# A change to a kernel

A Trainium2 kernel in raw Bass. Each change is traced through the code before it is run; then its result is given, and at the end why.

## The inputs

From the reference program:

~~~python
D_MODEL = 1024
BATCH = 1
SEQ = 512
DEPTH = 2
HG_HEADS = 4
HG_DIM = 128
HG_WIDTH = HG_HEADS * HG_DIM
HG_CHUNK = 64
NSA_HEADS = 8
NSA_KV_HEADS = 2
NSA_GROUP = NSA_HEADS // NSA_KV_HEADS
NSA_DIM = 64
NSA_WIDTH = NSA_HEADS * NSA_DIM
NSA_KV_WIDTH = NSA_KV_HEADS * NSA_DIM
CMP_LEN = 32
CMP_STRIDE = 16
CMP_HIDDEN = 256
SLC_LEN = 64
SLC_TOP = 16
SLC_QBLOCK = 32
WINDOW = 512
SWA_QBLOCK = 128
N_BRANCH = 3
MIX_WIDTH = HG_WIDTH + NSA_WIDTH
D_FF = ((8 * D_MODEL + 3 * 256 - 1) // (3 * 256)) * 256
ROPE_THETA = 10000.0
RMS_EPS = 1e-6
NEG = -1e30
FORCED_SCORE = 1e9
IN_SPLITS = (HG_WIDTH, HG_WIDTH, HG_WIDTH, HG_WIDTH, NSA_WIDTH,
             NSA_KV_WIDTH, NSA_KV_WIDTH, NSA_KV_WIDTH, NSA_KV_WIDTH, NSA_KV_WIDTH, NSA_KV_WIDTH,
             NSA_HEADS * N_BRANCH)
IN_WIDTH = sum(IN_SPLITS)
IN_SPLIT_POINTS = tuple(int(v) for v in np.cumsum(IN_SPLITS)[:-1])
DEPTH_2 = 1
HEAD_DIM = 64
FOX_HEADS = 8
FOX_WIDTH = FOX_HEADS * HEAD_DIM
DIFF_HEADS = 4
def setup_inputs(seed=0):
    out = dict(first_inputs(seed))
    for name, value in second_inputs(seed + 1).items():
        if name != "x":
            out[name + "_2"] = value
    return out
def setup_inputs(seed=0):
    import zlib
    import numpy as np
    out = dict(_drawn_inputs(seed))
    spreads = {}
    factors = {'hg_lb_logits': 5.621,
     'q_gain': 4.261,
     'k_gain': 4.115,
     'cmp_pe_k': 3.168,
     'g_mix_2': 3.455,
     'b_fgate_2': 4.58,
     'lambda_q2_2': 3.255,
     'lambda_k2_2': 8.0,
     'g_diff_sub_2': 7.875,
     'g_cross_2': 8.0,
     'g_mem_2': 8.0,
     'g_ffn_2': 2.915,
     'b_group_2': 8.0,
     'b_expert_2': 8.0,
     'g_final_2': 2.757}
    for name, (base, spread) in spreads.items():
        noise = np.random.default_rng([zlib.crc32(name.encode()), seed]).standard_normal(out[name].shape)
        drawn = base * np.exp(spread * noise) if base else spread * noise
        out[name] = __import__('jax').numpy.asarray(drawn.astype(out[name].dtype))
    for name, factor in factors.items():
        out[name] = (out[name] * factor).astype(out[name].dtype)
    return out
~~~

## The kernel

This version passes the check below. Parts that the changes do not touch are left out, as marked.

~~~python
from contextlib import ExitStack
import numpy as np
import concourse.bass as bass
from concourse import mybir
F32 = mybir.dt.float32
F32R = mybir.dt.float32r
BF16 = mybir.dt.bfloat16
I32 = mybir.dt.int32
ALU = mybir.AluOpType
ACT = mybir.ActivationFunctionType
AX = mybir.AxisListType
P = 128
# ... lines 13 to 18 left out
CMP_N = (T - 32) // 16 + 1
# ... lines 20 to 33 left out
T_WO = 34
T_FFI = 42
T_FFO = 86
T_LAYER = 108
B_FQ, B_FK, B_FV, B_DQ, B_DK, B_DV, B_GA, B_CK, B_CV = 0, 4, 8, 12, 16, 20, 24, 40, 42
B_AB, B_WO, B_CQ, B_CO, B_TILES = 44, 52, 60, 62, 64
NTILES = DEPTH * T_LAYER + B_TILES
# ... lines 41 to 46 stand in the diff
OVB = OVER + 1
NBLK = NEXP + OVB + 2
EMPTY = 8192.0
K_ONES, K_BEFORE, K_TID = (2 + QT) * P, (3 + QT) * P, (4 + QT) * P
K_GRAM = K_TID + 8
TWO_PI = 2 * np.pi
ROPES = 7
EV = dict(
# ... lines 55 to 61 left out
    f=4, ln=4, kd=4, kqexp=4, ediff=4, eexp=4, e=4, gram=16, at=16, qk=4,
# ... lines 63 to 74 left out
def build(nc, ring_w, xT_in, cols_in, misc_in, tabs_in, masks_in, par_in, sel_in, pos_in, memT_in, gfin_in,
          w_gate, w_up, w_down, hm_dram, y_dram, out):
    ctx = ExitStack()
    with ctx:
        def sb(name, shape, dt=F32):
            return ctx.enter_context(nc.sbuf_tensor(name, shape, dt))
        PS = ctx.enter_context(nc.psum_tensor("PS", [P, 8, 512], F32))
        xT = sb("xT", [P, KO, T])
# ... lines 83 to 86 left out
        xraw = sb("xraw", [P, 2 * KO * T])
# ... lines 88 to 90 left out
        ring = sb("ring", [P, RING, 1024])
        whi, = aliased(F32R, ("whi", [P, 2, 1024]))
        whi_f = sb("whi_f", [P, 2, 1024])
        wsm = sb("wsm", [P, 2, 7 * 24 + P], F32R)
        cols = sb("cols", [P, DEPTH, NCOL])
        lcol = sb("lcol", [P, NCOL])
        misc_all = sb("misc_all", [P, DEPTH, MISC])
        misc = sb("misc", [P, MISC])
# ... lines 99 to 105 stand in the diff
        lnb = sb("lnb", [P, T])
        cos, sin = tabs[:, 0:T], tabs[:, T:2 * T]
        ones_d, ones_h, ones_64, rotm, ident = (mats[:, i * P:i * P + P] for i in range(5))
        valid0 = mats[:, 5 * P:5 * P + 1]
        ident_b = maskb[:, 0:P]
        causal_b = maskb[:, P:2 * P]
        arena_r, = aliased(F32R, ("arena_r", [P, ARENA]))
        arena = sb("arena", [P, ARENA])
        def at_(off, *shape):
            n = int(np.prod(shape))
            assert off + n <= ARENA, (off, n)
            v = arena[:, off:off + n]
            if len(shape) == 2:
                v = v.rearrange("p (a b) -> p a b", b=shape[1])
            elif len(shape) == 3:
                v = v.rearrange("p (a b c) -> p a b c", b=shape[1], c=shape[2])
            elif len(shape) == 4:
                v = v.rearrange("p (a b c d) -> p a b c d", b=shape[1], c=shape[2], d=shape[3])
            return v
        kT = at_(3584, 4, T)
        qT = at_(5632, 4, T)
        mixT = at_(3584, 8, T)
# ... lines 128 to 134 stand in the diff
        VC = at_(19968, 2, 4, 64)
        E = at_(0, LEVELS, T)
        craw = at_(18944, 2, T)
        keT = at_(7680, 3, 4, P)
        Sst = at_(7680 + 1536, 4, P)
        qst = [[arena_r[:, 1024 * j + T * g:1024 * j + T * g + T] if j < 3 else xl[:, g, :] for g in range(2)]
# ... lines 141 to 147 left out
        act = at_(0, FFC, T)
        sqe = at_(0, KO, T)
        sq8 = at_(12288, KO, T)
        fq, fk, fv = at_(0, 4, T), at_(2048, 4, T), at_(4096, 4, T)
        dq, dk, dv = at_(6144, 4, T), at_(8192, 4, T), at_(10240, 4, T)
        sga = at_(12288, 16, T)
        msq = at_(16384, KO, MEM)
# ... lines 155 to 157 left out
        yg = [at_(1024 * i, D) for i in range(2 * QT)]
# ... lines 159 to 163 left out
        turned = PS[:, 0:2, :].rearrange("p c (a b) -> p (c a) b", b=P)
        sil, hid_tok = xn[TB:P, 2, :], xn[TB:P, 3, :]
        hT = [xn[:, 4, 4 * TB * u:4 * TB * u + 4 * TB].rearrange("p (a b) -> p a b", b=TB) for u in range(2)]
        memn = sb("memn", [P, KO, MEM])
        ftmp = sb("ftmp", [P, 2, T])
        ekb_r, = aliased(F32R, ("ekb_r", [P, 4, T]))
# ... lines 170 to 176 stand in the diff
        qgn = sb("qgn", [P, 4, T])
        first_down = (whi_f[:, :, :].rearrange("p a b -> p (a b)"), qgn[:, :, :].rearrange("p a b -> p (a b)"))
        qg, qnb = qgn[:, 0:2, :], qgn[:, 2:4, :]
        rrs = sb("rrs", [P, 2, T])
        rstd = rrs[:, 0, :]
        hsb = (rrs[:, 0, :], rrs[:, 1, :])
        Pr8 = (ftmp[:, 0, :], ftmp[:, 1, :], rrs[:, 1, :], qgn[:, 1, :], qgn[:, 3, :], rrs[:, 0, :], lnb, qgn[:, 0, :])
        PT4 = (sq2[:, 0, :], sq2[:, 1, :], gtmp[:, 0:T], gtmp[:, T:2 * T])
# ... lines 185 to 189 left out
        hid = sb("hid", [P, 2, 2, 62])
        kcr = sb("kcr", [P, 32])
        nmx = sb("nmx", [P, 4, 4])
        Lt = sb("Lt", [P, 2, 24])
        Rc = sb("Rc", [P, 24])
        gates = sb("gates", [P, QT, 24])
        lb = sb("lb", [P, DEPTH, 4])
        lbl = sb("lbl", [P, 8])
        lnl = sq2[:, 0, 0:P].rearrange("p (a b) -> p a b", b=64)
        sems = {k: ctx.enter_context(nc.semaphore(k)) for k in EV}
# ... lines 200 to 208 left out
        v_ch = ctx.enter_context(nc.semaphore("v_ch"))
# ... lines 210 to 212 left out
        sel = gtmp[:, :].rearrange("p (a b) -> p a b", b=P)
# ... lines 214 to 216 left out
        small = sb("small", [P, 16])
        cqT = gtmp[:, :].rearrange("p (a b) -> p a b", b=T)
# ... lines 219 to 226 left out
        pos = sb("pos", [P, 2, QT])
        wts = sb("wts", [P, 2, QT])
        slot8 = sb("slot8", [P, 3, 2 * QT])
        idxi = sb("idxi", [P, 2], I32)
        idyi = sb("idyi", [P, 2], I32)
# ... lines 232 to 234 left out
        ovi = sb("ovi", [P, 24], I32)
# ... lines 236 to 242 left out
        MS = {k: ctx.enter_context(nc.semaphore("m_" + k)) for k in (
# ... lines 244 to 246 left out
            "gm", "useD")}
        MS.update({k: [ctx.enter_context(nc.semaphore(f"m_{k}{u}")) for u in range(n)]
                   for k, n in (("xg", 2), ("wG", 4), ("wU", 4), ("wD", 4), ("wS", 2), ("yd", 2), ("yg", QT))})
        def lin(i, u, mult=1, c=0):
# ... lines 251 to 255 left out
        def blocks(eng, body, first, end):
            body(first // 2, 0, False, True)
            body(first // 2, 1, True, True)
            with eng.Fori(first // 2 + 1, end // 2 - 1) as i:
# ... lines 260 to 265 left out
        def nth(name, l, n):
            return l * EV[name] + (n + CREDIT.get(name, 0))
        NSA_BANKS = (0, 1, 7)
        NSA_QT = 18
        def nsa_items():
            items = []
            for qt in range(QT):
                q = slice(qt * P, qt * P + P)
                n = P * (qt + 1)
                bank = 5 + (qt + 1) % 2
                for br in range(2):
                    for h in (0, 4, 1, 5, 2, 6, 3, 7):
# ... lines 278 to 282 left out
                        items.append(dict(kind="full", qt=qt, n=n, sc=sc, nb=qt + 1, pv=pv, gate=3 * h + 1 + br))
                    if br:
                        continue
                    for g in range(2):
                        half = slice(64 * g, 64 * g + 64)
                        sc = [(0, P, ident_b, maskb[:, 2 * P + qt * P:3 * P + qt * P])]
                        for j in range(4):
                            sc.append((32 * j, 32 * j + CMP_N, qr[half, j, q], kcr[half, 0:CMP_N]))
                        pv = [(PS[64 * g:64 * g + 64, bank, P * j:P * j + P], VC[:, g, j, :], 0) for j in range(4)]
                        items.append(dict(kind="cmp", qt=qt, n=P, sc=sc, nb=1, pv=pv, g=g))
            full = cmp = 0
            for k, it in enumerate(items):
# ... lines 295 to 301 left out
        def block2_pairs():
            pairs, turn, scaled = [], 0, 0
            for qt in range(QT):
                qs, n = slice(qt * P, qt * P + P), P * (qt + 1)
                for j in range(8):
                    i, fox, its = j % 4, j >= 4, []
                    for c in range(2):
                        half = slice(64 * c, 64 * c + 64)
                        qq, kk = (fq, fk) if fox else (dq, dk)
                        sc = [(0, n, qq[half, i, qs], kk[half, i, 0:n])]
                        if fox:
                            sc.append((0, n, sel_r[:, 2 * i + c, :], negc_r[:, 0:n]))
                        its.append(dict(k=2 * len(pairs) + c, sc=sc + [(n - P, n, ident_b, causal_b)]))
                    nt = 2 if fox else 1
                    pairs.append(dict(m=len(pairs), qt=qt, n=n, nb=qt + 1, fox=fox, i=i, its=its, turns=range(turn, turn + nt),
# ... lines 317 to 320 left out
        def cross_pairs(m0, turn, scaled):
            pairs = []
            for m in range(8):
                qt, i = m // 2, m % 2
                its = []
                for c in range(2):
                    half = slice(64 * c, 64 * c + 64)
                    its.append(dict(k=2 * (m0 + m) + c, sc=[(0, MEM, cqT[half, i, qt * P:qt * P + P], ckT[half, i, :])]))
                pairs.append(dict(m=m0 + m, qt=qt, n=MEM, nb=2, fox=True, i=i, its=its,
# ... lines 330 to 357 left out
        done = slice(0, (QT - 1) * P)
        y_mix = [(fq if j < 4 else dq)[:, j % 4, done] for j in range(8)]
        last_q = slice((QT - 1) * P, QT * P)
        block = ctx.enter_context(nc.Block())
        @block.sync
        def _(sp):
# ... lines 364 to 368 left out
            def load_tiles(first, end):
                with sp.Fori(first // RING, end // RING) as i:
# ... lines 371 to 376 left out
            sp.dma_start(maskb[:, :].bitcast(mybir.dt.uint16), masks_in).then_inc(s_tab, 16)
            load_tiles(RING, PARAMS2_AT)
            sp.dma_start(par[:, 0:M_END], par_in).then_inc(sems["b_in"], 16)
            sp.dma_start(gtmp[:, 0:T].bitcast(I32), pos_in).then_inc(sems["b_in"], 16)
# ... lines 381 to 383 left out
            def load(w, i, u, e, h, free=False):
                if not free:
                    sp.wait_ge(MS["useD" if w == "D" else "gm"], lin(i, u, 2, h - 3))
                half = slice(2048 * h, 2048 * h + 2048)
# ... lines 388 to 435 left out
        def _(pool):
            def split(base, t, second=None):
                pool.wait_ge(slot[t % RING], base * (16 // RING) + 16 * (t // RING + 1))
                hi = whi[:, t % 2, :] if second is None else second
                if second is None:
# ... lines 441 to 452 left out
            def decayed(l, h, half):
# ... lines 454 to 456 left out
                for j in range(LEVELS)[4 * half:4 * half + 4]:
                    w = 64 >> j
                    e = E[:, j, :].rearrange("p (n two w) -> p n two w", two=2, w=w)
                    kv = kT[:, h, :].rearrange("p (n two w) -> p n two w", two=2, w=w)
                    qv = qT[:, h, :].rearrange("p (n two w) -> p n two w", two=2, w=w)
# ... lines 462 to 465 left out
            with pool.Fori(0, DEPTH) as l:
                base = l * T_LAYER
                for t in range(T_FFI):
                    for j, at in enumerate(DECAYED_AT):
                        if at == t:
# ... lines 471 to 543 left out
        def _(act_e):
# ... lines 545 to 593 left out
            def evac(l, t):
# ... lines 595 to 598 left out
                if t < 4:
                    ins = nc.scalar.activation(kT[:, t, :], src, ACT.Sigmoid)
                elif t < 8:
                    ins = nc.scalar.activation(qT[:, t - 4, :], src, ACT.Silu)
# ... lines 603 to 609 left out
            def step(l, kind, i):
# ... lines 611 to 628 left out
                elif kind == "decay":
                    ln_exp_tables()
                    act_e.wait_ge(sems["ediff"], nth("ediff", l, i + 1))
                    nc.scalar.activation(E[:, :, :], E[:, :, :], ACT.Exp).then_inc(sems["eexp"], 1)
                elif kind == "hi" and i == 3:
                    act_e.wait_ge(sems["tile"], nth("tile", l, T_HI + 4))
                    for st in range(4):
                        nc.scalar.activation(Vh[:, st, :], PS[:, 2 + st, :], ACT.Identity).then_inc(sems["vh"], 1)
# ... lines 637 to 664 left out
                elif kind == "qs":
                    act_e.wait_ge(sems["rope"], nth("rope", l, i + 1))
                    if i < 3:
                        act_e.wait_ge(sems["gram"], nth("gram", l, 16))
                    else:
                        act_e.wait_ge(sems["tile"], nth("tile", l, T_V + 2))
                    for g in range(2):
                        own = slice(64 * g, 64 * g + 64)
                        ins = nc.scalar.activation(qst[i][g][own, :], qr[own, i, :], ACT.Identity)
                    ins.then_inc(sems["qh"], 1)
                elif kind == "ks":
                    act_e.wait_ge(sems["rope"], nth("rope", l, 4 + i + 1))
                    act_e.wait_ge(sems["tile"], nth("tile", l, T_V + 2))
                    for g in range(2):
                        own = slice(64 * g, 64 * g + 64)
                        for rows in (own, slice(64 - 64 * g, 128 - 64 * g)):
                            ins = nc.scalar.activation(kst[i][g][0][rows, :], kr[own, i, :], ACT.Identity)
# ... lines 682 to 935 left out
            def xgt_a(i, u):
                act_e.wait_ge(MS["xt"], lin(i, u, 1, 1))
                act_e.wait_ge(MS["gm"], lin(i, u, 2, -2))
                nc.scalar.activation(xgT[u % 2], turned[:, :, 0:TB], ACT.Identity).then_inc(MS["xea"], 1)
            def silu(i, u):
                act_e.wait_ge(MS["gm"], lin(i, u, 2, 2))
# ... lines 942 to 971 left out
        def _(v):
            ch = {"base": 0, "n": 0}
            def v_step():
                ch["n"] += 1
                return ch["base"] + ch["n"]
# ... lines 977 to 988 left out
            def step(l, kind, i):
# ... lines 990 to 1009 left out
                elif kind == "gate_h":
                    v.wait_ge(sems["evac"], nth("evac", l, i + 1))
                    nc.vector.tensor_scalar(ftmp[:, i % 2, :], kT[:, i, :], lcol[:, C_LB + 4 + i:C_LB + 5 + i],
                                                  lcol[:, C_LB + i:C_LB + i + 1], ALU.mult, ALU.add).then_inc(v_ch, 1)
                    v.wait_ge(v_ch, v_step())
                    nc.vector.tensor_scalar(kT[:, i, :], ftmp[:, i % 2, :], -1.0, 1.0, ALU.mult, ALU.add
# ... lines 1016 to 1030 left out
                elif kind == "decay":
                    if i >= 1:
                        v.wait_ge(sems["gram"], nth("gram", l, 4 * i))
                    for j in range(LEVELS):
                        w = 64 >> j
                        e = E[:, j, :].rearrange("p (n two w) -> p n two w", two=2, w=w)
                        bv = bT[:, i, :].rearrange("p (n two w) -> p n two w", two=2, w=w)
                        ref = bv[:, :, 0, w - 1:w].broadcast_to([P, T // (2 * w), w])
                        nc.vector.tensor_tensor(e[:, :, 0, :], ref, bv[:, :, 0, :], ALU.subtract)
                        ins = nc.vector.tensor_tensor(e[:, :, 1, :], bv[:, :, 1, :], ref, ALU.subtract)
                    ins.then_inc(sems["ediff"], 1)
                elif kind == "gram":
# ... lines 1043 to 1054 stand in the diff
                    v.wait_ge(sems["e"], nth("e", l, i + 1))
                    v.wait_ge(sems["gram"], nth("gram", l, 4 * i + 4))
                    nc.vector.tensor_copy(ebl[:, i, :],
                                          ebuf[:, i % 2, :].rearrange("p (c t) -> p c t", t=P)[:, :, P - 1])
                    nc.vector.tensor_tensor(qT[:, i, :], qT[:, i, :], ebuf[:, i % 2, :], ALU.mult)
                    nc.vector.tensor_tensor(kT[:, i, :], kT[:, i, :], kdb[:, i % 2, :], ALU.mult
                                            ).then_inc(sems["qk"], 1)
# ... lines 1062 to 1068 left out
                elif kind == "rr":
# ... lines 1070 to 1076 left out
                    nc.vector.tensor_tensor(gtmp[:, 0:n], src, sn, ALU.mult)
                    nc.vector.tensor_tensor(gtmp[:, T:T + n], qnb[:, i % 2, 0:n], cs, ALU.mult).then_inc(v_ch, 1)
                    v.wait_ge(v_ch, v_step())
                    nc.vector.tensor_tensor(dst, gtmp[:, 0:n], gtmp[:, T:T + n], ALU.add).then_inc(sems["rope"], 1)
# ... lines 1081 to 1092 left out
                elif kind == "cmpo":
                    v.wait_ge(sems["vc"], nth("vc", l, 1))
                    for j in range(4):
                        rows = slice(32 * j, 32 * j + CMP_N)
                        ins = nc.vector.tensor_copy(VC[rows, :, j, :],
                                                    PS[rows, 6, P:2 * P].rearrange("p (g d) -> p g d", d=64))
                    ins.then_inc(sems["vcc"], 1)
                elif kind == "ql":
                    v.wait_ge(sems["qh"], nth("qh", l, i + 1))
                    for g in range(2):
                        own, other = slice(64 * g, 64 * g + 64), slice(64 - 64 * g, 128 - 64 * g)
                        ins = nc.vector.tensor_tensor(qst[i][g][other, :], qr[own, i, :], qst[i][g][own, :], ALU.subtract)
                    ins.then_inc(sems["ql"], 1)
                elif kind == "kl":
                    v.wait_ge(sems["kh"], nth("kh", l, i + 1))
                    for g in range(2):
                        own = slice(64 * g, 64 * g + 64)
                        for rows in (own, slice(64 - 64 * g, 128 - 64 * g)):
                            ins = nc.vector.tensor_tensor(kst[i][g][1][rows, :], kr[own, i, :], kst[i][g][0][own, :],
# ... lines 1112 to 1117 left out
                elif kind == "state":
                    if i < 3:
# ... lines 1120 to 1122 left out
                        for h in range(4):
                            d = PS[:, 5, P * h:P * h + P]
                            if i == 0:
                                ins = nc.vector.tensor_copy(Sst[:, h, :], d)
                            else:
                                ins = nc.vector.scalar_tensor_tensor(out=Sst[:, h, :], in0=Sst[:, h, :],
# ... lines 1129 to 1144 left out
                elif kind == "ffn":
                    def hidden_pair(j):
                        v.wait_ge(sems["rstd"], nth("rstd", l, 2))
                        for u in range(2):
# ... lines 1149 to 1152 left out
                            nc.vector.tensor_tensor(gtmp[:, T * u:T * u + T], PS[:, 2 * u + 1, :], rstd, ALU.mult
# ... lines 1154 to 1156 left out
                            nc.vector.tensor_tensor(act[:, j * 2 + u, :], sq2[:, u, :], gtmp[:, T * u:T * u + T],
# ... lines 1158 to 1177 left out
            def step2(kind, i):
# ... lines 1179 to 1190 left out
                elif kind == "angles":
                    ang, kf = gtmp[:, 0:T], gtmp[:, T:2 * T]
# ... lines 1193 to 1222 left out
                elif kind == "lam":
# ... lines 1224 to 1227 left out
                    nc.vector.tensor_reduce(small[:, 0:2], lnl[:, :, :], AX.X, ALU.add).then_inc(sems["dve_once"], 1)
# ... lines 1229 to 1253 left out
                elif kind == "rr":
# ... lines 1255 to 1258 left out
                    nc.vector.tensor_tensor(gtmp[:, 0:T], PS[:, 7, :], sin, ALU.mult)
                    nc.vector.tensor_tensor(gtmp[:, T:2 * T], qnb[:, i % 2, :], cos, ALU.mult).then_inc(v_ch, 1)
                    v.wait_ge(v_ch, v_step())
                    nc.vector.tensor_tensor(dst, gtmp[:, 0:T], gtmp[:, T:2 * T], ALU.add).then_inc(sems["rope"], 1)
# ... lines 1263 to 1267 left out
                elif kind == "merge":
                    for c in range(8):
# ... lines 1270 to 1274 left out
                        nc.vector.tensor_tensor(gtmp[:, 0:T], sga[:, c, :], PS[:, b, :], ALU.mult)
                        nc.vector.tensor_tensor(gtmp[:, T:2 * T], sga[:, 8 + c, :], PS[:, b + 1, :], ALU.mult
                                        ).then_inc(v_ch, 1)
                        v.wait_ge(v_ch, v_step())
                        nc.vector.tensor_tensor(merged[:, c, :], gtmp[:, 0:T], gtmp[:, T:2 * T], ALU.add
# ... lines 1280 to 1326 left out
            def cmp_scaled(l, it):
# ... lines 1328 to 1331 left out
                nc.vector.tensor_reduce(tot, pr, AX.X, ALU.add).then_inc(v_ch, 1)
# ... lines 1333 to 1343 left out
            def attend_nsa(l):
                for s in range(len(NSA) + NSA_V + 2):
                    it = item_at(NSA, s)
                    if it:
                        k, n = it["k"], it["n"]
                        v.wait_ge(sems["sc"], nth("sc", l, k + 1))
                        if it["kind"] == "cmp":
# ... lines 1351 to 1353 left out
                            nc.vector.tensor_reduce(nmx[:, k % 4, :], scores, AX.X, ALU.max).then_inc(v_ch, 1)
# ... lines 1355 to 1359 left out
                        else:
                            nc.vector.tensor_reduce(nmx[:, k % 4, 0:1], PS[:, NSA_BANKS[k % 3], 0:n], AX.X, ALU.max,
# ... lines 1362 to 1394 left out
                    if qt is not None:
                        v.wait_ge(sems["yh"], nth("yh", l, qt + 1))
                        cols = slice(qt * P, qt * P + P)
                        nc.vector.tensor_tensor(otl[:, :, cols], PS[:, 5 + (qt + 1) % 2, :].rearrange(
                            "p (j t) -> p j t", t=P), oth[:, :, cols], ALU.subtract).then_inc(sems["ofree"], 1)
            def maxes(l, pr, bank_of):
                for it in pr["its"]:
                    k = it["k"]
                    v.wait_ge(sems["sc"], nth("sc", l, k + 1))
                    nc.vector.tensor_reduce(nmx[:, k % 4, 0:1], PS[:, bank_of(k), 0:pr["n"]], AX.X, ALU.max, negate=True
# ... lines 1405 to 1460 left out
            def attend_cross(l):
                for m in range(len(CROSS) + B2_V):
# ... lines 1463 to 1471 left out
                    if m >= 4 and m % 2 == 0:
                        qt = m // 2 - 2
                        qs = slice(qt * P, qt * P + P)
# ... lines 1475 to 1508 left out
            assert ch["n"] == V_FIRST, ch["n"]
            v.wait_ge(s_in, 16)
            with v.Fori(0, DEPTH) as l:
                ch["n"] = 0
                ch["base"] = l * V_CH + V_FIRST
                for kind, i in DVE_STEPS:
                    step(l, kind, i)
                assert ch["n"] == V_CH, ch["n"]
            ch["n"] = 0
            ch["base"] = DEPTH * V_CH + V_FIRST
# ... lines 1519 to 1527 left out
            gm, gs, prm, v1, v2, dd = (rt[:, 16 + 4 * j:20 + 4 * j] for j in (0, 2, 3, 4, 5, 1))
# ... lines 1529 to 1538 left out
            red(gm, g4, AX.X, ALU.max).then_inc(v_ch, 1)
            v.wait_ge(v_ch, v_step())
            ge = rt[:, 0:16].rearrange("p (q g) -> p q g", g=4)
            tt(ge, g4, gm.unsqueeze(2).broadcast_to([P, 4, 4]), ALU.subtract).then_inc(MS["rq"], 1)
# ... lines 1543 to 1546 left out
            tt(pri, g4, gm.unsqueeze(2).broadcast_to([P, 4, 4]), ALU.is_equal).then_inc(v_ch, 1)
# ... lines 1548 to 1550 left out
            red(prm, pri, AX.X, ALU.max).then_inc(v_ch, 1)
# ... lines 1552 to 1565 left out
            def first_best(vmax, oh):
                red(vmax, em[:, :, :], AX.X, ALU.max).then_inc(v_ch, 1)
# ... lines 1568 to 1572 left out
                red(prm, tmpe[:, :, :], AX.X, ALU.max).then_inc(v_ch, 1)
# ... lines 1574 to 1589 left out
            more = gtmp[:, 0:7 * NEXP].rearrange("p (e j) -> p e j", j=7)
# ... lines 1591 to 1593 left out
            red(ovc, more, AX.X, ALU.add).then_inc(v_ch, 1)
# ... lines 1595 to 1615 left out
            for k, oh in enumerate((oh1, oh2)):
                tt(tmpe[:, :, :], rnk[:, :, :], oh[:, :, :], ALU.mult).then_inc(v_ch, 1)
                v.wait_ge(v_ch, v_step())
                red(pos[:, k, :], tmpe[:, :, :], AX.X, ALU.add).then_inc(v_ch, 1)
# ... lines 1620 to 1628 left out
            red(blkno, reach[:, :, 1:], AX.X, ALU.add).then_inc(v_ch, 1)
# ... lines 1630 to 1657 left out
            j8 = gtmp[:, 0:512].rearrange("p (j e) -> p j e", e=NEXP)
            j8b = gtmp[:, 512:1024].rearrange("p (j e) -> p j e", e=NEXP)
# ... lines 1660 to 1670 left out
            red(small[:, 0:16], j8, AX.X, ALU.add).then_inc(v_ch, 1)
# ... lines 1672 to 1676 left out
            red(gs, ge, AX.X, ALU.add).then_inc(v_ch, 1)
# ... lines 1678 to 1732 left out
        def _(pe):
            mm = nc.tensor.matmul
            def mm3(out, a, b, start, stop, skip_group_check=False):
                mm(out, a[0], b[0], start=start, stop=False, skip_group_check=skip_group_check)
                mm(out, a[0], b[1], start=False, stop=False, skip_group_check=skip_group_check)
                return mm(out, a[1], b[0], start=False, stop=stop, skip_group_check=skip_group_check)
            def weights(t, cols):
                return whi[:, t % 2, cols], wlo[:, t % RING, cols]
            def feature_major(l, out, t, wait, wait_low=None):
                if wait is None:
                    for c in range(KO):
                        ins = mm3(out, weights(t, slice(c * P, c * P + P)), (xh[:, c, :], xl[:, c, :]),
                                  start=(c == 0), stop=(c == 7))
                    return ins
                for c in range(KO):
                    pe.wait_ge(sems["xh"], nth("xh", l, wait + c + 1))
                    for w in weights(t, slice(c * P, c * P + P)):
# ... lines 1750 to 1754 left out
            def step(l, kind, i):
# ... lines 1756 to 1760 left out
                elif kind == "hi":
                    if i == 0:
                        pe.wait_ge(sems["at"], nth("at", l, 16))
                    pe.wait_ge(sems["split"], nth("split", l, T_HI + i + 1))
                    for k in range(2):
                        ko = 2 * i + k
                        for st in range(4):
                            ins = mm3(PS[:, 2 + st, :], [x[:, ko, st * P:st * P + P] for x in (xh, xl)],
                                      weights(T_HI + i, slice(k * T, k * T + T)), start=(ko == 0), stop=(ko == 7))
                    ins.then_inc(sems["tile"], 1)
                elif kind == "v":
# ... lines 1772 to 1774 left out
                    for k in range(4):
                        ko = 4 * i + k
                        for st in range(4):
                            a = [x[:, ko, st * P:st * P + P] for x in (xh, xl)]
                            b = weights(T_V + i, slice(k * 256, k * 256 + 256))
                            for j, (x, w) in enumerate(((a[0], b[0]), (a[0], b[1]), (a[1], b[0]))):
                                ins = mm(PS[:, 2 + st // 2, 256 * (st % 2):256 * (st % 2) + 256], x, w,
                                         start=(ko == 0 and j == 0 and st % 2 == 0), stop=(ko == 7 and j == 2),
                                         skip_group_check=True)
                    ins.then_inc(sems["tile"], 1)
                elif kind == "gram":
# ... lines 1786 to 1800 stand in the diff
                        pe.wait_ge(sems["evac"], nth("evac", l, 12 + i + 1))
                    else:
                        pe.wait_ge(sems["kce"], nth("kce", l, 1))
                    pe.wait_ge(sems["rrstd"], nth("rrstd", l, i))
                    dst = PS[:, 6, 0:n] if i < 6 else PS[:, 5, 256:256 + n]
                    mm(dst, ones_64, sq2[:, i % 2, 0:n], start=True, stop=True).then_inc(sems["stat"], 1)
                elif kind == "rr":
# ... lines 1808 to 1823 left out
                elif kind == "cmpt":
# ... lines 1825 to 1832 left out
                    for pr in range(4 * q, 4 * q + 4):
# ... lines 1834 to 1836 left out
                        for hc in range(2):
                            of = 2 * CMP_N * hc
                            w = (pr % 4) * 256 + hc * P
                            ins = mm(PS[:, 1 - kv, of:of + 2 * CMP_N], ring[:, (T_CMP + i) % RING, w:w + P],
                                     rhs, start=(pr == 0 and hc == 0), stop=(pr == 15), skip_group_check=True)
# ... lines 1842 to 1859 left out
                elif kind == "ket":
# ... lines 1861 to 1865 left out
                    for h in range(4):
                        ins = nc.tensor.transpose(PS[:, 5 - i % 2, h * P:h * P + P], kT[:, h, i * P:i * P + P], ident)
                    ins.then_inc(sems["ket"], 1)
                elif kind == "state":
# ... lines 1870 to 1874 left out
                        pe.wait_ge(sems["s"], nth("s", l, i))
                    if i >= 2:
                        pe.wait_ge(sems["oc"], nth("oc", l, i - 1))
                    if i < 3:
                        pe.wait_ge(sems["kec"], nth("kec", l, i + 1))
                        for h in range(4):
                            ins = mm(PS[:, 5, h * P:h * P + P], keT[:, i, h, :], Vh[:, i, h * P:h * P + P],
# ... lines 1882 to 1891 stand in the diff
                    if i == 0:
                        pe.wait_ge(sems["vn"], nth("vn", l, 2))
                    if i >= 2:
                        pe.wait_ge(sems["hrs"], nth("hrs", l, i - 1))
                    mm(PS[:, 2 + i % 2, :], ones_h, sq2[:, i % 2, :], start=True, stop=True).then_inc(sems["hst"], 1)
                elif kind == "attention":
                    pe.wait_ge(s_tab, 32)
# ... lines 1899 to 1939 left out
            def step2(kind, i):
# ... lines 1941 to 1961 left out
                elif kind == "tok":
# ... lines 1963 to 1965 left out
                    for q in range(nt):
                        pe.wait_ge(sems["split"], nth("split", l, t0 + q + 1))
                        for k in range(2):
                            ko = 2 * q + k
                            for st in range(4):
                                toks, of = slice(st * P, st * P + P), slice(k * T, k * T + T)
# ... lines 1972 to 1985 left out
                elif kind == "merge":
                    pe.wait_ge(sems["yl"], 10)
                    for c in range(8):
# ... lines 1989 to 1994 left out
                        for k in range(8):
                            ins = mm3(PS[:, b + k // 4, :], weights(B_AB + c, slice(k * P, k * P + P)),
# ... lines 1997 to 2018 left out
            def kouter_pair(l, t, k, first, second, buf=None, streamed=True):
                buf = k % 2 if buf is None else buf
                halves = ((whi[:, t % 2, :], t, buf), (second, t + 1, 1 - buf))
                for j, c in PAIR:
# ... lines 2023 to 2027 left out
                    of = slice(c * P, c * P + P)
                    ins = mm3(PS[:, c, :], (hi[:, of], wlo[:, w % RING, of]), (xs[:, b, 0, :], xs[:, b, 1, :]),
                              start=first and j == 0, stop=j == 1)
# ... lines 2031 to 2034 left out
            def kouter(l, wait_t, t, k, first, last, chunks=range(8), buf=None):
# ... lines 2036 to 2039 left out
                for c in chunks:
                    ins = mm3(PS[:, c, :], weights(t, slice(c * P, c * P + P)), (xs[:, buf, 0, :], xs[:, buf, 1, :]),
                              start=first, stop=bool(last))
# ... lines 2043 to 2047 left out
            def scores(l, pr, bank_of, nb):
# ... lines 2049 to 2051 left out
                for it in its:
                    lo, hi, lhsT, rhs = it["sc"][0]
                    ins = mm(PS[:, bank_of(it["k"]), lo:hi], lhsT, rhs, start=True, stop=(len(it["sc"]) == 1),
                             skip_group_check=True)
                    if len(it["sc"]) == 1:
                        ins.then_inc(sems["sc"], 1)
                for it in its:
                    for j, (lo, hi, lhsT, rhs) in enumerate(it["sc"][1:]):
                        ins = mm(PS[:, bank_of(it["k"]), lo:hi], lhsT, rhs, start=False, stop=(j == len(it["sc"]) - 2),
                                 skip_group_check=True)
                        if j == len(it["sc"]) - 2:
                            ins.then_inc(sems["sc"], 1)
            def nsa_scores(l, it):
# ... lines 2065 to 2073 left out
                for j, (lo, hi, lhsT, rhs) in enumerate(it["sc"]):
                    ins = mm(PS[:, NSA_BANKS[k % 3], lo:hi], lhsT, rhs, start=(j == 0), stop=(j == len(it["sc"]) - 1),
                             skip_group_check=True)
# ... lines 2077 to 2088 left out
            def pv_pair(l, one, two):
                pe.wait_ge(sems["pt"], nth("pt", l, two["k"] + 1))
                qt, first = one["qt"], one["k"] % NSA_QT == 0
                if one["k"] == 0:
                    pe.wait_ge(sems["vcc"], nth("vcc", l, 1))
                if first and qt >= 2:
                    pe.wait_ge(sems["ofree"], nth("ofree", l, qt - 1))
                n = len(one["pv"])
                for i in range(n):
                    for it in (one, two):
                        o, w, b = it["pv"][i]
                        ins = mm(o, w, PT4[it["k"] % 4][:, b * P:b * P + P], start=first and i == 0,
                                 stop=it["k"] % NSA_QT >= NSA_QT - 2 and i == n - 1, skip_group_check=True)
# ... lines 2102 to 2124 left out
            def mix_part(l, c, j):
# ... lines 2126 to 2129 left out
                ins = mm3(PS[:, c, :], weights(t, slice(of, of + P)), (oth[:, j, :], otl[:, j, :]),
                          start=(j == 0 and c < 6), stop=(j == 3), skip_group_check=True)
                if j == 3:
                    ins.then_inc(sems["tile" if c % 2 else "res"], 1)
            def turn_rows(l, pr, Pr):
                if not pr["fox"]:
                    pe.wait_ge(sems["mixtok"], nth("mixtok", l, 4 * pr["qt"] + pr["i"] + 1))
                for j, t in enumerate(pr["turns"]):
# ... lines 2138 to 2145 left out
            def products(l, pr, values, bank, PT):
                i, nb = pr["i"], pr["nb"]
                pe.wait_ge(sems["pt"], nth("pt", l, pr["turns"][-1] + 1))
                for kb in range(nb):
                    for j, t in enumerate(pr["turns"]):
# ... lines 2151 to 2155 left out
                        ins = mm(o, w, PT[t % 4][:, kb * P:kb * P + P], start=(i == 0 and kb == 0), stop=(kb == nb - 1),
                                 skip_group_check=True)
# ... lines 2158 to 2221 left out
            def out_part(l, c, k, bank):
# ... lines 2223 to 2230 left out
                ins = mm3(PS[:, bank, :], weights(t, slice(of, of + P)), (woh[k], wol[k]), start=(k == 0),
                          stop=(k == 3 and c < 6), skip_group_check=True)
                if k == 3:
                    ins.then_inc(sems["tile" if c % 2 else "wpart"], 1)
            def gate_part(l, n):
# ... lines 2236 to 2240 left out
                for c in (2 * q, 2 * q + 1):
                    ins = mm3(PS[:, 2, :], weights(t, slice(c * P, c * P + P)), (xh[:, c, :], xl[:, c, :]),
# ... lines 2243 to 2253 left out
            ones_b, before_b = maskb[:, K_ONES:K_ONES + P], maskb[:, K_BEFORE:K_BEFORE + P]
# ... lines 2255 to 2262 left out
            for qt in range(QT):
                for j, half in enumerate((lnb, ftmp[:, 0, :])):
# ... lines 2265 to 2300 left out
            def gate_up(i, u):
                pe.wait_ge(MS["xea"], lin(i, u, 1, 1))
                pe.wait_ge(MS["hm"], lin(i, u, 1, 0))
                for h in range(2):
                    pe.wait_ge(MS["wG"][2 * (u % 2) + h], (i + u // 2) * 16 + 16)
                    pe.wait_ge(MS["wU"][2 * (u % 2) + h], (i + u // 2) * 16 + 16)
                    for c in range(4 * h, 4 * h + 4):
                        of = slice(T * c, T * c + T)
# ... lines 2309 to 2311 left out
                    ins.then_inc(MS["gm"], 1)
# ... lines 2313 to 2319 left out
            def down(i, u, quarters=range(4), bank=5):
# ... lines 2321 to 2324 left out
                first = isinstance(i, int) and i == u == 0
                for k in quarters:
                    if first:
# ... lines 2328 to 2330 left out
                    w = first_down[k // 2][:, 1024 * (k % 2):1024 * (k % 2) + 1024] if first else (
# ... lines 2332 to 2381 left out
    + [("trig", 0), ("feat", 7), ("flog", 0), ("tok", 0)]
    + [("feat", 8), ("msq", 0), ("feat", 9), ("rr", 0), ("feat", 10), ("rr", 1), ("feat", 11), ("norm", 1), ("rr", 2)]
    + [x for i in range(12, 16) for x in (("feat", i), ("rr", i - 9))] + [("tok", 1), ("rr", 7)]
    + [("attention", 0), ("merge", 0), ("kouter", 0), ("norm", 2), ("feat", 34), ("feat", 35), ("cross", 0),
       ("kouter", 1), ("norm", 3)])
PAIR = [(0, 0), (0, 1)] + [x for c in range(2, 8) for x in ((0, c), (1, c - 2))] + [(1, 6), (1, 7)]
PARAMS2_AT = 204
# ... lines 2389 to 2395 stand in the diff
    out = np.zeros((NTILES, P, 1024), np.float32)
    for l in range(DEPTH):
        w, base = a["w_in"][l], l * T_LAYER
        hq, hf, hi, hg, nq, kc, vc, ks, vs, kw, vw = (w[:, o:o + n] for o, n in (
            (0, 512), (512, 512), (1024, 512), (1536, 512), (2048, 512), (2560, 128), (2688, 128), (2816, 128),
            (2944, 128), (3072, 128), (3200, 128)))
        for i in range(4):
# ... lines 2403 to 2412 left out
        for j, x in enumerate((a["cmp_w1_k"][l], a["cmp_w1_v"][l])):
# ... lines 2414 to 2444 left out
def block2_params(a):
# ... lines 2446 to 2453 left out
    for j, name in enumerate(("lambda_q1_2", "lambda_k1_2", "lambda_q2_2", "lambda_k2_2")):
# ... lines 2455 to 2463 left out
def layer_columns(a):
    out = np.zeros((P, DEPTH, NCOL), np.float32)
    for l in range(DEPTH):
# ... lines 2467 to 2470 left out
        for j, br in enumerate((1, 2, 0)):
            out[:, l, C_KG + (j + 1) % 3] = np.tile(a["k_gain"][l][br], 2)
        for j, pe in enumerate((a["cmp_pe_k"][l], a["cmp_pe_v"][l])):
# ... lines 2474 to 2487 left out
def constants():
# ... lines 2489 to 2495 left out
        if m % 64 < 32:
            rot[m + 32, m] = -1.0
        else:
            rot[m - 32, m] = 1.0
    valid = np.zeros((P, P))
    valid[31:, 0] = 1.0
# ... lines 2502 to 2511 stand in the diff
    for qt in range(QT):
        n = np.arange(P) % 32
        ok = (n[None, :] < CMP_N) & (n[None, :] * 16 + 31 <= tok[qt][:, None])
        masks.append(np.where(ok, 0.0, NEG))
    masks += [np.ones((P, P)), s < t]
    tid = np.zeros((P, 8))
    tid[:, 0] = p
    tid[:, 1:1 + QT] = np.arange(QT) * P
    masks += [tid] + gm
# ... lines 2521 to 2552 left out
~~~

## The check

Each version is built for the chip and then run in the instruction-level simulator with its race detector on. The run must end, and the outputs must be finite and agree with the reference within bounds. A version can fail by a data race, a semaphore race, a deadlock, NaN or inf, wrong values, a read of memory that it has not written, or a refusal by the build. The simulator fills memory that was never written with NaN and refuses most reads of bytes that still belong to an earlier tile.

## Change 1, to the kernel above

~~~diff
--- before.py
+++ after.py
@@ -41,6 +41,7 @@
 C_MIX, C_FFN, C_GN, C_QG, C_KG, C_PE, C_LB, NCOL = 0, 8, 16, 17, 18, 21, 85, 93
 ARENA = 20480
 LEVELS = 7
+GRAM = LEVELS * 64
 MISC = 8 * 24 + 2 * 2 * 64
 M_MIX, M_MEM, M_CROSS, M_FFN, M_SUB, M_FREQ, M_BF, M_WF, M_LAM, M_WGE, M_BGE, M_IOTA, M_E, M_P, M_Q, M_END = (
     0, 8, 16, 24, 32, 33, 34, 35, 99, 355, 643, 679, 807, 839, 840, 848)
@@ -99,7 +100,7 @@
         tabs_r, = aliased(F32R, ("tabs_r", [P, 2 * T]))
         tabs = sb("tabs", [P, 2 * T])
         mats = sb("mats", [P, 5 * P + 1])
-        maskb = sb("maskb", [P, K_GRAM + 8 * P], BF16)
+        maskb = sb("maskb", [P, K_GRAM + GRAM], BF16)
         eps = sb("eps", [P, 4])
         grp = eps[:, 2:4]
         sq2 = sb("sq2", [P, 2, T])
@@ -128,7 +129,8 @@
         bT = at_(7680, 4, T)
         sgT = at_(9728, 4, T)
         Vh = at_(11776, 4, T)
-        AT = at_(13824, 16, P)
+        AT = at_(13824, 16, 64)
+        AT0 = at_(13824 + 1024, 16, 64)
         qr = at_(15872, 4, T)
         kr = at_(17920, 2, T)
         Vn = at_(18944, 4, 256)
@@ -170,7 +172,7 @@
         ekb = sb("ekb", [P, 4, T])
         ebuf, kdb = ekb[:, 0:2, :], ekb[:, 2:4, :]
         ebl = sb("ebl", [P, 4, 4])
-        gmask = maskb[:, K_GRAM:K_GRAM + 8 * P]
+        gmask = maskb[:, K_GRAM:K_GRAM + GRAM]
         one = sb("one", [P, 1])
         gtmp = sb("gtmp", [P, 8 * P])
         xs, = aliased(F32R, ("xs", [P, 2, 2, T]))
@@ -1043,12 +1045,14 @@
                     if i == 0:
                         v.wait_ge(s_tab, 32)
                     v.wait_ge(sems["gram"], nth("gram", l, i + 1))
-                    b = 2 + 2 * (i % 2)
-                    nc.vector.tensor_tensor(gtmp[:, :], PS[:, b:b + 2, :].rearrange("p a b -> p (a b)"),
-                                            gmask, ALU.mult).then_inc(v_ch, 1)
+                    b = 2 + i % 4
+                    nc.vector.tensor_tensor(gtmp[:, 0:GRAM], PS[:, b, 0:GRAM], gmask, ALU.mult).then_inc(v_ch, 1)
+                    nc.vector.tensor_copy(AT0[0:64, i, :], PS[0:64, b, GRAM:GRAM + 64])
                     v.wait_ge(v_ch, v_step())
-                    nc.vector.tensor_reduce(AT[:, i, :], gtmp[:, :].rearrange("p (l t) -> p t l", t=P),
-                                            AX.X, ALU.add).then_inc(sems["at"], 1)
+                    nc.vector.tensor_reduce(AT[:, i, :], gtmp[:, 0:GRAM].rearrange("p (l t) -> p t l", t=64),
+                                            AX.X, ALU.add).then_inc(v_ch, 1)
+                    v.wait_ge(v_ch, v_step())
+                    nc.vector.tensor_copy(AT0[64:P, i, :], AT[64:P, i, :]).then_inc(sems["at"], 1)
                     v.wait_ge(sems["at"], nth("at", l, i + 1))
                 elif kind == "qk":
                     v.wait_ge(sems["kqexp"], nth("kqexp", l, i + 1))
@@ -1786,15 +1790,16 @@
                     h, c = i // 4, i % 4
                     if c == 0:
                         pe.wait_ge(sems["e"], nth("e", l, h + 1))
-                    if i >= 2:
-                        pe.wait_ge(sems["at"], nth("at", l, i - 1))
-                    b = 2 + 2 * (i % 2)
-                    t = slice(c * P, c * P + P)
+                    if i >= 4:
+                        pe.wait_ge(sems["at"], nth("at", l, i - 3))
+                    b = 2 + i % 4
+                    first, second = (slice(c * P + 64 * hb, c * P + 64 * hb + 64) for hb in range(2))
+                    mm(PS[0:64, b, GRAM:GRAM + 64], E[:, 0, first], E[:, 0, second], start=True, stop=True)
                     for j in range(LEVELS):
-                        mm(PS[:, b + j // 4, (j % 4) * P:(j % 4) * P + P], E[:, j, t], E[:, j, t],
-                           start=True, stop=True)
-                    mm(PS[:, b + 1, 3 * P:4 * P], kT[:, h, t], qT[:, h, t], start=True, stop=True
-                       ).then_inc(sems["gram"], 1)
+                        for hb, t in enumerate((first, second)):
+                            a, x = (E[:, j + 1, t], E[:, j + 1, t]) if j < LEVELS - 1 else (kT[:, h, t], qT[:, h, t])
+                            ins = mm(PS[64 * hb:64 * hb + 64, b, 64 * j:64 * j + 64], a, x, start=True, stop=True)
+                    ins.then_inc(sems["gram"], 1)
                 elif kind == "rs":
                     n = T if i < 6 else CMP_N
                     if i < 6:
@@ -1882,10 +1887,15 @@
                                      start=True, stop=True)
                         ins.then_inc(sems["ds"], 1)
                     for h in range(4):
+                        ins = mm(PS[:, 6 + i % 2, h * P:h * P + 64], Vh[0:64, i, h * P:h * P + P], AT[0:64, 4 * h + i, :],
+                                 start=(h == 0), stop=(i == 0), skip_group_check=True)
+                    for h in range(4):
                         o = PS[:, 6 + i % 2, h * P:h * P + P]
-                        ins = mm(o, Vh[:, i, h * P:h * P + P], AT[:, 4 * h + i, :], start=True, stop=(i == 0))
+                        ins = mm(o[:, 64:P], Vh[:, i, h * P:h * P + P], AT0[:, 4 * h + i, :], start=False, stop=(i == 0),
+                                 skip_group_check=True)
                         if i:
-                            ins = mm(o, Sst[:, h, :], qT[:, h, i * P:i * P + P], start=False, stop=True)
+                            ins = mm(o, Sst[:, h, :], qT[:, h, i * P:i * P + P], start=False, stop=True,
+                                     skip_group_check=True)
                     ins.then_inc(sems["osum"], 1)
                 elif kind == "hn":
                     pe.wait_ge(sems["hsq"], nth("hsq", l, i + 1))
@@ -2389,7 +2399,7 @@
 DECAYED_AT = [7, 9, 13, 13, 17, 17, 20, 20]
 A_CH = 2 + ROPES + 4
 V_FIRST = 4
-V_CH = 110 + V_FIRST
+V_CH = 126 + V_FIRST
 def lhs_tile(w):
     return w.reshape(KO, P, -1).transpose(1, 0, 2)
 def ring_tiles(a):
@@ -2502,10 +2512,11 @@
     mats = [np.full((P, P), 1.0 / D), np.full((P, P), 1.0 / P), ones_64, rot, np.eye(P), valid]
     s, t = p[:, None], p[None, :]
     gm = []
-    for j in range(LEVELS):
+    s64, t64 = s % 64, t[:, 0:64]
+    for j in range(1, LEVELS):
         w = 64 >> j
-        gm.append((s // (2 * w) == t // (2 * w)) & (s // w % 2 == 0) & (t // w % 2 == 1))
-    gm.append(s == t)
+        gm.append((s64 // (2 * w) == t64 // (2 * w)) & (s64 // w % 2 == 0) & (t64 // w % 2 == 1))
+    gm.append(s64 == t64)
     tabs = np.concatenate([np.cos(ang), np.sin(ang)] + mats, 1).astype(np.float32)
     tok = np.arange(T).reshape(QT, P)
     masks = [np.eye(P), np.where(t > s, NEG, 0.0)]
~~~

### Trace

1. The hunks in order:
   - A constant `GRAM = LEVELS * 64` = 448.
   - `maskb` shrinks from `K_GRAM + 1024` to `K_GRAM + 448` bf16 columns.
   - `AT` becomes 16x64 at 13824, and the new `AT0` is 16x64 at 14848.
   - `gmask` is 448 wide.
   - DVE "gram" reads one bank, `2 + i % 4`, writes `AT` and `AT0`, and takes one more `v_ch` step.
   - PE "gram" writes 64x64 blocks in one bank and waits `at` for i-3 from i=4.
   - PE "state" splits the output columns of banks 6 and 7 over `AT` and `AT0`.
   - `V_CH` is 126 + 4.
   - `constants()` makes masks 64 wide.

2. Space and layout. `AT` covers 13824 to 14848 and `AT0` covers 14848 to 15872, where `qr = at_(15872, 4, T)` begins. Together they are exactly the old 16x128 `AT`. Entry 0 of `AT0` is now written at 14848, where old entry 8 stood. Could an earlier owner of those bytes still be live at gram 0? The printed overlaps are `sq8` (12288 to 16384) and `sga`. `sq8` also covers old entry 0 at 13824, though its row for 14848 is row 5 rather than row 3. No printed reader of `sq8` falls among the gram steps. Views in left-out lines cannot be judged. SBUF use shrinks.

3. Masks. The list has j = 1..6 (w = 32..1) plus the diagonal, so seven arrays of [P,64], 448 columns. This equals `maskb[:, K_GRAM:K_GRAM + GRAM]`. `s64 = s % 64` gives both partition halves the same pattern, and each half holds its own diagonal block. For w=64 the old mask was all ones exactly for s<64, t>=64. That block now goes unmasked to `AT0[0:64]`.

4. PE gram, geometry. Take i=0: b=2, first=0:64, second=64:128. The cross product writes PS[0:64, 2, 448:512] with rows s from `E[:, 0, first]` (k side) and columns t from the second half (q side). The orientation is right. For j=0..5 the levels are `E[:, j + 1, t]`, up to index 6, which lies inside 7. j=6 uses `kT`, `qT`, matching the diagonal mask in slot 6. Each j writes both partition halves, so columns 0:448 are written on all 128 partitions. Column 448+64 = 512 is the bank end.

5. PSUM bits in gram. Every product has `start=True, stop=True`. A start clears bits and not data over the bank and the written quadrants, as the Trainium skill on PSUM states. Nothing accumulates here, so each block keeps its data. Outputs starting at partition 64 with 64 rows are a 64-column tile, and the skill permits different column tiles to use one bank. All these products use the full 128 rows.

6. Bank reuse. Gram 4 writes bank 2 after `at` reaches 1, so gram 0 is drained. Gram 9 waits for 6, so grams 0..5 are drained, and gram 5 had the same bank 3. Gram 15 waits for 12, covering gram 11 in bank 5. DVE reads bank b while PE writes another of the four.
   Could another PE step have relied on the stronger old wait? Before, after gram i, grams i-1 and i could both be undrained, and together they covered banks 2 to 5. No bank was implied free then either. "hi" at i=0 waits `at` 16 before banks 2 to 5. Closed.

7. Operand lifetime. "decay" overwrites `E` after `gram` 4*i, and "qk" changes `qT`, `kT` after 4*i+4. The increment is on `ins`, the last product (j=6, hb=1). Matmuls complete in program order by the TensorE page, so the increment covers the cross product too.

8. DVE gram. `tensor_tensor` on `gtmp[:, 0:GRAM]` increments `v_ch`, and `tensor_copy` to `AT0[0:64]` has no increment. Then a wait, and the reduce over "p (l t) -> p t l" gives [P,64] in `AT` with a `v_ch` increment. Another wait follows, and the copy of `AT[64:P]` to `AT0[64:P]` increments `at`. The read of `AT` follows the wait for the reduce, so read-after-write is fenced. Is the unincremented `AT0[0:64]` copy covered for PE? It precedes the reduce on the strict-FIFO VectorE queue. The reduce has been waited on and the final copy comes later still. The next gram writes `gtmp` only after `v.wait_ge(sems["at"], ...)`, past the reduce. The PSUM reads are fp32 with one PSUM input, and the copies stay in their own partitions.

9. Count of `v_ch`. One extra `v_step()` per gram, 16 per layer: 110+4 becomes 126+4 = 130. This satisfies `assert ch["n"] == V_CH`. Increments and steps stay paired, so the base `l * V_CH + V_FIRST` holds for layer 1. The `at` count stays 16 per layer.

10. State, first loop, i=0: bank 6. h=0 starts and clears bits over the whole bank on all four quadrants, writing columns 0:64. h=1..3 with `start=False` find clear bits at 128:192 and so on, and overwrite. `Vh[0:64]` with `AT[0:64]` starts at partition 0 on both sides, K=64, M=128. This is the first half's own diagonal block.

11. State, second loop. `o[:, 64:P]` with the full `Vh` and `AT0` contracts 128 rows: 0:64 the cross block, 64:128 the second half's diagonal block. Bits at 64:128 of each head are still clear, so it overwrites. For i=1..3 the product of `Sst` and `qT` over all 128 columns finds bits set in both halves and adds. No later start falls in this bank before `osum`, and `skip_group_check=True` stands on all three. Index `4 * h + i` matches gram h, c.

12. Does a K=64 product followed by a K=128 product in the same bank race as different row tiles? The first loop uses rows 0 to 63 and the second uses all rows, so they share those row groups. The printed `scores` routine does likewise (64-row halves, then `ident_b` on 128 rows, same bank). The skill's collision case is different row tiles of one tiling mode. It does not describe mixed row counts, so this rests on the overlap of rows.

13. Producers of the state operands: "hi" waits for `at` 16 and comes before `Vh` is evacuated ("hi" tiles, then `vh`), so `AT` and `AT0` are complete. The bank 6 and 7 drains use `oc`, whose wait stands before the new products.

14. Deadlock: PE's waits on `at` became weaker, and DVE's new wait is on its own preceding instruction. No cycle can arise from either.

15. Weighing. Algebra, bits, counts and bank rotation all close. The riskiest new access is the `start=False` write of `o[:, 64:P]`, closed by `start=(h == 0)` clearing the whole bank once. What is left is unseen aliases of 14848 to 15872 and left-out lines. The forecast is that the version passes.

Verdict before the run: it passes the check (chance of passing: 88 in 100).

### Result

The version passed the check. It also gave the right result on a Trainium2 chip.

## Why change 1 passed

A near version failed with a data race:

~~~text
PsumBankConflict: PSUM bank conflict (core 0): PE WRITE(PS) and the earlier PE WRITE(PS) both use PSUM bank 6, partitions 0-31, and nothing orders them: the earlier instruction is PE instruction #968 and engine PE is only synchronized with PE instructions through #963. PSUM collision: two Tensor Engine matmuls from different row tiles (stationary operands at SBUF partitions 0 and 64, tiling mode 64x128) write the same PSUM bank quadrant (partitions 0-127 and 0-127) without ordering. The PE array runs different row tiles of one tiling mode concurrently; on trn2 this is NRT error 1004 (PSUM_COLLISION) at 4 or more fp32 columns per matmul and silently wrong sums at 1-2 columns.
[cut]
~~~

From that version to this one:

~~~diff
--- before.py
+++ after.py
@@ -1051,5 +1051,7 @@
                     v.wait_ge(v_ch, v_step())
                     nc.vector.tensor_reduce(AT[:, i, :], gtmp[:, 0:GRAM].rearrange("p (l t) -> p t l", t=64),
-                                            AX.X, ALU.add).then_inc(sems["at"], 1)
+                                            AX.X, ALU.add).then_inc(v_ch, 1)
+                    v.wait_ge(v_ch, v_step())
+                    nc.vector.tensor_copy(AT0[64:P, i, :], AT[64:P, i, :]).then_inc(sems["at"], 1)
                     v.wait_ge(sems["at"], nth("at", l, i + 1))
                 elif kind == "qk":
@@ -1886,10 +1888,10 @@
                         ins.then_inc(sems["ds"], 1)
                     for h in range(4):
+                        ins = mm(PS[:, 6 + i % 2, h * P:h * P + 64], Vh[0:64, i, h * P:h * P + P], AT[0:64, 4 * h + i, :],
+                                 start=(h == 0), stop=(i == 0), skip_group_check=True)
+                    for h in range(4):
                         o = PS[:, 6 + i % 2, h * P:h * P + P]
-                        for rows in (slice(0, 64), slice(64, P)):
-                            mm(o[:, rows], Vh[rows, i, h * P:h * P + P], AT[rows, 4 * h + i, :], start=True, stop=False,
-                               skip_group_check=True)
-                        ins = mm(o[:, 64:P], Vh[0:64, i, h * P:h * P + P], AT0[0:64, 4 * h + i, :], start=False,
-                                 stop=(i == 0), skip_group_check=True)
+                        ins = mm(o[:, 64:P], Vh[:, i, h * P:h * P + P], AT0[:, 4 * h + i, :], start=False, stop=(i == 0),
+                                 skip_group_check=True)
                         if i:
                             ins = mm(o, Sst[:, h, :], qT[:, h, i * P:i * P + P], start=False, stop=True,
@@ -2398,5 +2400,5 @@
 A_CH = 2 + ROPES + 4
 V_FIRST = 4
-V_CH = 110 + V_FIRST
+V_CH = 126 + V_FIRST
 def lhs_tile(w):
     return w.reshape(KO, P, -1).transpose(1, 0, 2)
~~~

The place most likely to break is the output sum in PE "state", where several products with different contraction rows share bank 6 or 7. The new code puts only one partial-row product per head there, `Vh[0:64, i, ...]` with `AT[0:64, 4 * h + i, :]`. The other half contracts all 128 rows through `AT0[:, 4 * h + i, :]`, so no 64-row stationary operand at partition 64 writes the bank.

The near version looped `for rows in (slice(0, 64), slice(64, P))`. Both products wrote all 128 partitions of bank 6 in different columns. The message names operands "at SBUF partitions 0 and 64, tiling mode 64x128"; the pair is likely two of these `Vh` products. The rule comes from the message and the Trainium skill's PSUM page: different row tiles of one tiling mode must not write one bank and quadrant unordered, and disjoint columns do not help.

The full-row product needs the second diagonal block in `AT0`. `nc.vector.tensor_copy(AT0[64:P, i, :], AT[64:P, i, :])` supplies it before `at` is incremented. Its extra wait accounts for 16 more `v_ch` increments, 110 to 126. The single `start=(h == 0)` clears the bank's bits once; each later column range first overwrites, then, from i=1, the `Sst` product adds.

The trace in hindsight. The forecast was right. Steps 10 to 12 decided it: bits cleared once, full-row contraction through `AT0`, and no second row tile of the same mode. Step 12 rested partly on inference about 64-row and 128-row products mixed in one bank. The simulator pass and the correct chip result support this use. Step 15 named the `start=False` write as the riskiest access; the near version shows that row tiles were the sharper risk, which step 12 had raised. Step 2 left aliases in unseen lines open, and step 13 covered banks 6 and 7 by `oc`, which is waited on only from i=2. The pass shows no harm from either in this run.

To carry over. When a matmul is split along its contraction rows, check whether products whose stationary operands start at partitions 0 and 64 write the same PSUM bank and quadrant unordered, even in disjoint columns. If one part is widened to all 128 rows, check that every added row of its moving operand is written before the signal that PE waits on.
